# A change to a kernel

A Trainium2 kernel in Tile. Each change is traced through the code before it is run; then its result is given, and at the end why.

## The inputs

From the reference program:

~~~python
D_MODEL = 2048
BATCH = 1
SEQ = 512
DEPTH = 1
CHUNK = 64
PLE_DIM = 256
DN_HEADS = 16
DN_HEAD_DIM = 128
DN_WIDTH = DN_HEADS * DN_HEAD_DIM
SHORT_CONV = 4
CONV_CH = D_MODEL
CONV_KERNEL = 31
N_BRANCHES = 2
EPS = 1e-6
IN_SIZES = (3 * DN_WIDTH,
            DN_WIDTH,
            DN_HEADS,
            DN_HEADS,
            2 * CONV_CH,
            CONV_CH,
            N_BRANCHES * D_MODEL)
IN_COLS = sum(IN_SIZES)
kernel_name = "hybrid_gdn_conformer_streaming_block"
_drawn_inputs = setup_inputs
def setup_inputs(seed: int = 0) -> dict:
    key = jax.random.key(seed)
    ks = jax.random.split(key, 24)
    f32 = jnp.float32
    nrm = lambda k, shape, s: jax.random.normal(k, shape, f32) * s
    gain = lambda k, shape: 1.0 + 0.05 * jax.random.normal(k, shape, f32)
    dt = jnp.exp(jax.random.uniform(ks[7], (DEPTH, DN_HEADS), f32, np.log(1e-3), np.log(1e-1)))
    return {
        "x": nrm(ks[0], (BATCH, SEQ, D_MODEL), 1.0),
        "p": nrm(ks[1], (DEPTH, BATCH, SEQ, PLE_DIM), 1.0),
        "g_pre": gain(ks[2], (DEPTH, D_MODEL)),
        "w_in": nrm(ks[3], (DEPTH, D_MODEL, IN_COLS), D_MODEL ** -0.5),
        "b_gate": nrm(ks[4], (DEPTH, N_BRANCHES * D_MODEL), 0.02),
        "w_conv_qkv": nrm(ks[5], (DEPTH, SHORT_CONV, 3 * DN_WIDTH), SHORT_CONV ** -0.5),
        "a_log": jnp.log(jax.random.uniform(ks[6], (DEPTH, DN_HEADS), f32, 1.0, 16.0)),
        "dt_bias": dt + jnp.log(-jnp.expm1(-dt)),
        "g_dn_out": gain(ks[8], (DEPTH, DN_HEAD_DIM)),
        "w_dw": nrm(ks[9], (DEPTH, CONV_KERNEL, CONV_CH), CONV_KERNEL ** -0.5),
        "b_dw": nrm(ks[10], (DEPTH, CONV_CH), 0.02),
        "ln_g": gain(ks[11], (DEPTH, CONV_CH)),
        "ln_b": nrm(ks[12], (DEPTH, CONV_CH), 0.02),
        "w_br_a": nrm(ks[13], (DEPTH, DN_WIDTH, D_MODEL), DN_WIDTH ** -0.5),
        "w_br_b": nrm(ks[14], (DEPTH, CONV_CH, D_MODEL), CONV_CH ** -0.5),
        "w_out": nrm(ks[15], (DEPTH, D_MODEL, D_MODEL), D_MODEL ** -0.5),
        "g_post": gain(ks[16], (DEPTH, D_MODEL)),
        "w_ple_gate": nrm(ks[17], (DEPTH, D_MODEL, D_MODEL), D_MODEL ** -0.5),
        "w_ple_proj": nrm(ks[18], (DEPTH, PLE_DIM, D_MODEL), PLE_DIM ** -0.5),
        "g_ple": gain(ks[19], (DEPTH, D_MODEL)),
    }
def setup_inputs(seed=0):
    import zlib
    import numpy as np
    out = dict(_drawn_inputs(seed))
    spreads = {}
    factors = {'b_gate': 8.0, 'b_dw': 4.292, 'ln_g': 3.024, 'ln_b': 8.0}
    for name, (base, spread) in spreads.items():
        noise = np.random.default_rng([zlib.crc32(name.encode()), seed]).standard_normal(out[name].shape)
        drawn = base * np.exp(spread * noise) if base else spread * noise
        out[name] = __import__('jax').numpy.asarray(drawn.astype(out[name].dtype))
    for name, factor in factors.items():
        out[name] = (out[name] * factor).astype(out[name].dtype)
    return out
~~~

## The kernel

This version passes the check below. Parts that the changes do not touch are left out, as marked.

~~~python
from collections import deque
from contextlib import ExitStack
import numpy as np
import concourse.bass as bass
import concourse.tile as tile
from concourse import mybir
F32 = mybir.dt.float32
F32R = mybir.dt.float32r
AF = mybir.ActivationFunctionType
ALU = mybir.AluOpType
AX = mybir.AxisListType.X
P = 128
T = 512
NTT = T // P
D = 2048
NK = D // P
NH = 16
CHUNK = 64
EPS = 1e-6
PLE = 256
TAPS = 31
LOP = 23
# ... lines 23 to 28 stand in the diff
GLU_TILE0 = 65
ZB_TILE0 = 97
V_GPRE = 0
V_CONV = V_GPRE + NK
V_DW = V_CONV + QKV_TILES * 4
V_BDW = V_DW + NK * TAPS
V_LNG = V_BDW + NK
V_LNB = V_LNG + NK
V_GDN = V_LNB + NK
# ... lines 38 to 69 left out
def _body(ctx, tc, A, out):
    nc = tc.nc
    PSUM = bass.MemoryType.PSUM
    mm = nc.tensor.matmul
    const = ctx.enter_context(tc.tile_pool(name="const", bufs=1, side="right"))
    rawp = ctx.enter_context(tc.tile_pool(name="rawp", bufs=3, side="right"))
    ring = ctx.enter_context(tc.tile_pool(name="ring", bufs=4))
    hpool = ctx.enter_context(tc.tile_pool(name="hpool", bufs=32))
    slots = ctx.enter_context(tc.tile_pool(name="slots", bufs=21, side="right"))
    small = ctx.enter_context(tc.tile_pool(name="small", bufs=2, side="right"))
    dram = ctx.enter_context(tc.tile_pool(name="dram", bufs=1, space=bass.MemoryType.DRAM))
# ... lines 81 to 84 left out
    nc.gpsimd.memset(half_c, 0.5)
    mhalf_c = const.tile([P, 8], F32, name="mhalf_c")
    nc.gpsimd.memset(mhalf_c, -0.5)
    pin = tc.keep_in_program_order
    def cc(col, n=P):
        return cst[:, col:col + n]
    def vv(col, n=1):
# ... lines 92 to 98 stand in the diff
        src = prep_src.popleft()
        raw = rawp.tile([P, 1024], F32, tag="raw", name="raw", bufs=3)
        nc.sync.dma_start(raw, src)
        for q in range(2):
            rq = raw[:, q * T:(q + 1) * T]
            w = ring.tile([P, 1024], F32R, tag="w", name="w")
# ... lines 105 to 110 stand in the diff
    def next_piece():
        while len(prepped) < 3 and prep_src:
            prep()
        return prepped.popleft()
    jobs = deque()
    active = []
    def spawn(gen, period, key=None):
        active.append([gen, period, period, key])
    def tick():
        for a in list(active):
            a[2] -= 1
            if a[2] <= 0:
                steps = next(a[0], "end")
                if steps == "end":
                    active.remove(a)
                else:
                    a[2] = steps or a[1]
    def finish(key=None):
        while any(key is None or a[3] == key for a in active):
            for a in list(active):
                if (key is None or a[3] == key) and next(a[0], "end") == "end":
                    active.remove(a)
    def run_jobs():
        while jobs:
            jobs.popleft()()
    gps = ctx.enter_context(tc.tile_pool(name="gps", bufs=2, space=PSUM, side="right"))
    def w_in_tile(t):
        return A["w_in"][t]
    def gemm_cm(src, rhs, evac):
        if src is not None:
            prep_src.extend([src[0], src[1]])
        def job():
            ps = gps.tile([P, T], F32, tag="g", name="g")
            for qt in range(4):
                hi, lo = next_piece()
                for kk in range(4):
                    k = qt * 4 + kk
                    rh, rl = rhs[k]
                    wh = hi[:, kk * P:(kk + 1) * P]
                    wl = lo[:, kk * P:(kk + 1) * P]
                    mm(ps, wh, rh, start=(k == 0), stop=False)
                    tick()
                    mm(ps, wh, rl, start=False, stop=False)
                    tick()
                    mm(ps, wl, rh, start=False, stop=(k == NK - 1))
                    tick()
            evac(ps)
        jobs.append(job)
    hT = []
    pe_dram = dram.tile([4, NTT, P, T], F32, name="pe_dram")
    def embed_in():
        pT = []
        for k in range(2):
            pr = slots.tile([P, T], F32, tag="s", name="pr")
            nc.scalar.dma_start(pr, A["pT"][k])
            ph = slots.tile([P, T], F32R, tag="s", name="ph")
            nc.scalar.copy(ph, pr)
            pl = slots.tile([P, T], F32R, tag="s", name="pl")
            nc.vector.tensor_tensor(pl, pr, ph.bitcast(F32), ALU.subtract)
            pT.append((ph, pl))
        return pT
    def embed(j, pT, xps):
        ps = [xps.tile([P, T], F32, tag="xp", name="e_ps") for _ in range(NTT)]
        for k in range(2):
            wh, wl = prepped.popleft()
            lh, ll = pT[k]
            for tt in range(NTT):
                b = slice(tt * P, (tt + 1) * P)
                mm(ps[tt], lh[:, b], wh, start=k == 0, stop=False)
                mm(ps[tt], lh[:, b], wl, start=False, stop=False)
                mm(ps[tt], ll[:, b], wh, start=False, stop=k == 1)
        for tt in range(NTT):
# ... lines 183 to 186 left out
    def load_x():
        with tc.tile_pool(name="xin", bufs=1) as xin, tc.tile_pool(name="xps", bufs=6, space=PSUM) as xps:
# ... lines 189 to 229 left out
    g_dram = dram.tile([2, NTT, 4, P, T], F32, name="g_dram")
    zb_dram = dram.tile([NK, P, T], F32, name="zb_dram")
    def zb_tile(i, src=True):
        def f(ps):
            t = slots.tile([P, T], F32, tag="s", name="zb")
            nc.scalar.activation(t, ps, AF.Silu)
            nc.sync.dma_start(zb_dram[i], t)
# ... lines 237 to 239 left out
    LO, HI = slice(0, 256), slice(256, 512)
    B11, B12, B22, B21 = range(4)
    OPND = {"P1": "A11", "Q5": "S1", "P7": "S3", "P6": "S2", "P3": "S4", "P2": "A12", "Q4": "A22"}
    def stepper(gen, n=1):
        def f(k=None):
            for _ in range(n):
                next(gen, None)
        return f
    def z_phase():
# ... lines 249 to 252 left out
        S = {n: [None] * 4 for n in ("S1", "S2", "S3", "S4")}
# ... lines 254 to 261 left out
        def form():
            for k2 in range(4):
# ... lines 264 to 268 left out
                s1 = slots.tile([P, T], F32, tag="s", name="zsf")
                s3_ = slots.tile([P, T], F32, tag="s", name="zsf")
                both = [(2 * k2 + n, slice(n * 256, n * 256 + 256)) for n in range(2)]
# ... lines 272 to 304 left out
            raw = rawp.tile([P, 1024], F32, tag="raw", name="raw", bufs=3)
# ... lines 306 to 346 left out
        def run(products, side=None):
            ps = {pr: [zps.tile([P, T], F32, tag="z", name="zp") for _ in range(2)] for pr in products}
            for q in range(4):
                for pr in products:
                    for n in range(2):
                        wh, wl = piece()
                        for t in range(2):
                            lh, ll = opnd(OPND[pr], 2 * q + n, t)
                            mm(ps[pr][t], lh, wh, start=q + n == 0, stop=False)
                            mm(ps[pr][t], ll, wh, start=False, stop=False)
                            mm(ps[pr][t], lh, wl, start=False, stop=q == 3 and n == 1)
                    if side:
                        side()
            return ps
        def unit_s(name):
            return slots.tile([P, T], F32, tag="s", name=name)
# ... lines 363 to 378 left out
        gen = form()
# ... lines 380 to 386 left out
        for grp, jp in [(g, n) for g in WZ for n in range(2)]:
            rows = None if grp == "z" else bias_rows(grp, jp)
            ps = run(("P1", "Q5"), stepper(gen, 2))
            s1, s5 = [], []
# ... lines 391 to 399 left out
            u2 = [unit_s("zu") for _ in range(2)]
# ... lines 401 to 419 left out
    def ba_job():
        ps = gps.tile([P, T], F32, tag="g", name="g")
        for qt in range(4):
            hi, lo = next_piece()
            both = hi_lo[id(hi)]
# ... lines 425 to 439 left out
    hd = heads_ctx.enter_context(tc.tile_pool(name="hd", bufs=2))
    wps = heads_ctx.enter_context(tc.tile_pool(name="wps", bufs=2, space=PSUM))
    sps = heads_ctx.enter_context(tc.tile_pool(name="sps", bufs=4, space=PSUM))
    hp1 = heads_ctx.enter_context(tc.tile_pool(name="hp1", bufs=1))
# ... lines 444 to 453 left out
    VP = hp1.tile([P, 8, 2, 64], F32, name="VP")
# ... lines 455 to 461 left out
    def beta_decay(ps):
# ... lines 463 to 466 left out
        for tt in range(NTT):
# ... lines 468 to 536 left out
        blk = hp1.tile([P, P], F32R, name="blk")
# ... lines 538 to 543 left out
        for gi in range(NH // 2):
# ... lines 545 to 552 left out
            pr = wps.tile([P, T], F32, tag="w", name="r_ps")
# ... lines 554 to 556 left out
            ed = hd.tile([P, 2, NTT, 64], F32, tag="W", name="E_mk", bufs=1)
# ... lines 558 to 571 left out
        nc.scalar.activation(y, ps, AF.Copy, scale=vv(w0 + 3))
# ... lines 573 to 577 left out
        def f(ps):
            y = conv4(ps, 16 + h)
            kc = hd.tile([P, T], F32, tag="kc", name="kc", bufs=2)
            nc.scalar.activation(kc, y, AF.Silu)
            kq = hd.tile([P, NTT, 4, 64], F32, tag="kq", name="kq", bufs=4)
            nc.gpsimd.tensor_copy(kq[:, :, 0::3, :], kc.rearrange("p (t x i) -> p t x i", x=2, i=64))
            hstate[h].update(kc=kc, kq=kq)
        return f
    def evac_q(h):
        def f(ps):
            y = conv4(ps, h)
            nc.scalar.activation(hstate[h]["kq"][:, :, 1:3, :], y.rearrange("p (t x i) -> p t x i", x=2, i=64), AF.Silu)
        return f
    def evac_v(h):
        def f(ps):
            y = conv4(ps, 32 + h)
            vc = hd.tile([P, T], F32, tag="vc", name="vc", bufs=2)
            nc.scalar.activation(vc, y, AF.Silu)
            hstate[h].update(vc=vc)
        return f
    def head_scan(g, hh, G):
# ... lines 599 to 605 left out
        S = None
        for c in range(8):
# ... lines 608 to 623 left out
            if c < 7:
# ... lines 625 to 628 left out
                S2 = hd.tile([P, P], F32, tag="S", name="S", bufs=4)
# ... lines 630 to 633 left out
                S = S2
# ... lines 635 to 641 left out
        for tt in range(NTT):
# ... lines 643 to 650 left out
        for tt in range(NTT):
# ... lines 652 to 655 left out
        for tt in range(NTT):
# ... lines 657 to 663 left out
    def group(g):
# ... lines 665 to 671 left out
        W = hd.tile([P, 8, 2, 64], F32, tag="W", name="W", bufs=1)
# ... lines 673 to 762 left out
        for qd in (0, 2, 1, 3):
            r = slice(32 * qd, 32 * qd + 32)
            b, par = 32 * (qd % 2), qd // 2
            dst = VP[r, :, par, b:b + 32]
# ... lines 767 to 770 left out
        py = wps.tile([P, 8, 32], F32, tag="w", name="py")
# ... lines 772 to 807 left out
    u_t = [None] * NK
# ... lines 809 to 813 left out
    waiting = deque()
# ... lines 815 to 817 left out
        def f(ps):
            sg = cpool[0].tile([P, T], F32, tag=cpool[1], name="sg")
            nc.scalar.activation(sg, ps, AF.Sigmoid)
            sg_t[i] = sg
        return f
    def filtered(i, y):
        if not acc:
            acc.append(y)
# ... lines 826 to 828 left out
    def near(held=True):
        if not waiting or len(taken) == NK:
# ... lines 831 to 833 left out
        if ups and held:
            up = ups.tile([P, T], F32, tag="u", name="up")
            nc.scalar.copy(up, u)
# ... lines 837 to 842 left out
    def convs():
        ready = last = None
        while scanning[0] < NH // 2 - 1:
            yield 4
        while len(done) < NK:
            ready = ready or near()
            if not ready:
                if last and len(taken) == NK:
# ... lines 851 to 866 left out
    def side_convs():
        for _ in range(SIDE):
            while not waiting:
# ... lines 870 to 872 left out
            for s in range(1, TAPS):
                pr = s2.tile([P, T], F32, tag="s2", name="pr")
                nc.scalar.activation(pr[:, s:], u[:, 0:T - s], AF.Copy, scale=vv(w0 + TAPS - 1 - s))
                pin(nc.gpsimd.tensor_tensor(y[:, s:], y[:, s:], pr[:, s:], ALU.add))
# ... lines 877 to 879 left out
    def evac_glu_a(i):
        def f(ps):
            sg = sg_t.pop(i)
            nc.vector.tensor_tensor(sg, ps, sg, ALU.mult)
            waiting.append((i, sg))
        return f
    def glu_b(i):
        gemm_cm(w_in_tile(GLU_TILE0 + 16 + i), hT, evac_glu_b(i))
    def glu_a(i):
        gemm_cm(w_in_tile(GLU_TILE0 + i), hT, evac_glu_a(i))
    def glu_pair(i):
        glu_b(i)
        glu_a(i)
# ... lines 893 to 924 stand in the diff
        for h in pair:
            gemm_cm(w_in_tile(16 + h), hT, evac_k(h))
            gemm_cm(w_in_tile(h), hT, evac_q(h))
# ... lines 928 to 934 stand in the diff
    mixed = [[None] * 4 for _ in range(NTT)]
    gate_b = [[None] * 4 for _ in range(NTT)]
    jobs.append(lambda: spawn(convs(), CP, "convs"))
    for i in range(2, 5):
        glu_pair(i)
    run_jobs()
    finish("heads")
    heads_ctx.close()
    s2_ctx = ExitStack()
    lop = s2_ctx.enter_context(tc.tile_pool(name="lop", bufs=LOP))
    s2 = s2_ctx.enter_context(tc.tile_pool(name="s2", bufs=40 - LOP))
    yps = s2_ctx.enter_context(tc.tile_pool(name="yps", bufs=4, space=PSUM))
    ups = s2_ctx.enter_context(tc.tile_pool(name="ups", bufs=2, space=PSUM))
    cpool[:] = [s2, "s2"]
    low_part[0] = nc.gpsimd
    def low(n, name, dt=F32R):
        return lop.tile([P, T], dt, tag="lop", name=name) if n < LOP else s2.tile([P, T], dt, tag="s2", name=name)
    oT = []
    def split_oa():
        for h in range(NH):
            oh = low(2 * h, "oh")
            nc.scalar.copy(oh, o_a[h])
            ol = low(2 * h + 1, "ol")
            pin(nc.gpsimd.tensor_tensor(ol, o_a[h], oh.bitcast(F32), ALU.subtract))
            oT.append((oh, ol))
            yield
    jobs.append(lambda: spawn(side_convs(), 16, "convs"))
    branch_ps = {}
    def branch(W, j, q, lhs, evac, side=None):
        prep_src.extend([W[j, 2 * q], W[j, 2 * q + 1]])
        def job():
            if q == 0:
                branch_ps[j] = [yps.tile([P, T], F32, tag="y", name="yp") for _ in range(NTT)]
            ps = branch_ps[j]
            for k in range(4 * q, 4 * q + 4):
                wh, wl = next_piece()
                if side:
                    side(k)
                for tt in range(NTT):
                    b = slice(tt * P, (tt + 1) * P)
                    lh, ll = lhs[k]
                    mm(ps[tt], lh[:, b], wh, start=k == 0, stop=False)
                    tick()
                    mm(ps[tt], lh[:, b], wl, start=False, stop=False)
                    tick()
                    mm(ps[tt], ll[:, b], wh, start=False, stop=k == NK - 1)
                    tick()
            if q == 3:
                for tt in range(NTT):
                    evac(j, tt, ps[tt])
        jobs.append(job)
    def evac_ya(j, tt, ps):
        nc.vector.tensor_tensor(mixed[tt][j], ps, mixed[tt][j], ALU.mult)
    def load_gate(j):
        for tt in range(NTT):
            mixed[tt][j] = slots.tile([P, T], F32, tag="s", name="gt")
            nc.sync.dma_start(mixed[tt][j], g_dram[0, tt, j])
    ya = [(j, q) for j in range(4) for q in range(4)]
    def next_ya():
        j, q = ya.pop(0)
        if q == 1:
            jobs.append(lambda: load_gate(j))
        branch(A["w_br_a"], j, q, oT, evac_ya)
    for i in range(5, NK):
        glu_pair(i)
        if i == 5:
            jobs.append(lambda: spawn(split_oa(), 40, "oa"))
        if i == 11:
            jobs.append(lambda: finish("oa"))
        if i > 11:
            next_ya()
    uT = [None] * NK
    zb = [None] * NK
    ones = cc(C_ONES)
    def hp(name):
        return hpool.tile([P, T], F32, tag="h", name=name)
    def layer_norm():
        for i in range(NK):
            while i not in done:
                yield
            u_t[i] = hp("ur")
            nc.sync.dma_start(u_t[i], u_dram[i])
            yield 1
        low_part[0] = nc.vector
        pm = ups.tile([P, T], F32, tag="u", name="sum_ps")
        mm(pm, ones, acc[0], start=True, stop=True)
        mean = ups.tile([P, T], F32, tag="u", name="mean_ps")
        nc.scalar.activation(mean, pm, AF.Copy, scale=1.0 / D)
        acc2 = hp("acc2")
        yield 6
        for i in range(NK):
            u = u_t[i]
            pin(nc.vector.tensor_tensor(u, u, mean, ALU.subtract))
            sq = hp("lsq") if i else acc2
# ... lines 1029 to 1032 left out
        pvr = ups.tile([P, T], F32, tag="u", name="var_ps")
        for tt in range(NTT):
            mm(pvr[:, tt:tt + 1], acc2[:, tt * P:(tt + 1) * P], ones[:, 0:1], start=True, stop=True)
        var = lnp.tile([P, NTT], F32, name="var")
        nc.vector.tensor_scalar(var, pvr[:, 0:NTT], 1.0 / D, EPS, ALU.mult, ALU.add)
        rst = lnp.tile([P, NTT], F32, name="rst")
        nc.gpsimd.tensor_tensor(rst, var, mhalf_c[:, 0:NTT], ALU.pow)
# ... lines 1040 to 1077 stand in the diff
    CC = [None] * 8
    Sf = {}
    def sw_split(pool, tag, src):
        hi = pool.tile([P, T], F32R, tag=tag, name="oph")
        nc.scalar.copy(hi, src)
        lo = pool.tile([P, T], F32R, tag=tag, name="opl")
        nc.vector.tensor_tensor(lo, src, hi.bitcast(F32), ALU.subtract)
        return hi, lo
    cm = {}
    def halves(k2):
        for n in range(2):
            yield 2 * k2 + n, slice(n * 256, n * 256 + 256)
    def turned(kk):
        ps = gps.tile([P, T], F32, tag="g", name="tp")
        for tt in range(NTT):
            c = (kk % 4) * P
            nc.tensor.transpose(ps[:, tt * P:(tt + 1) * P], mixed[tt][kk // 4][:, c:c + P], ident)
        return ps
    def combine_low(k2):
        while added[k2 // 2] < NTT:
            yield
        ah = hpool.tile([P, T], F32R, tag="h", name="ah")
        al = hpool.tile([P, T], F32R, tag="h", name="al")
        s3_ = hpool.tile([P, T], F32, tag="h", name="sf")
        for kk, c in halves(k2):
            ps = turned(kk)
            yield 2
            cm[kk] = slots.tile([P, T], F32, tag="s", name="cm")
            nc.scalar.copy(cm[kk], ps)
            nc.scalar.copy(ah[:, c], cm[kk][:, LO])
            nc.vector.tensor_tensor(al[:, c], cm[kk][:, LO], ah[:, c].bitcast(F32), ALU.subtract)
            nc.vector.tensor_tensor(s3_[:, c], cm[kk][:, LO], cm[kk][:, HI], ALU.subtract)
            yield
        AW["A11"][k2] = (ah, al)
        Sf[k2] = s3_
    def combine_high(k2):
        while added[k2 // 2 + 2] < NTT:
            yield
        two = [turned(kk + 8) for kk, _ in halves(k2)]
        yield 2
        s1 = slots.tile([P, T], F32, tag="s", name="sf")
        for ps, (kk, c) in zip(two, halves(k2)):
            CC[kk] = sw_split(hpool, "h", ps)
        yield
        for ps, (kk, c) in zip(two, halves(k2)):
            nc.vector.tensor_tensor(s1[:, c], cm[kk][:, HI], ps[:, HI], ALU.subtract)
        AW["S1"][k2] = sw_split(hpool, "h", s1)
        yield
        for kk, c in halves(k2):
            nc.vector.tensor_tensor(s1[:, c], s1[:, c], cm[kk][:, LO], ALU.subtract)
        AW["S2"][k2] = sw_split(slots, "s", s1)
        yield
        for ps, (kk, c) in zip(two, halves(k2)):
            nc.vector.tensor_tensor(s1[:, c], ps[:, LO], s1[:, c], ALU.add)
# ... lines 1132 to 1160 stand in the diff
    lnp_ctx.close()
    s2_ctx.close()
# ... lines 1163 to 1172 stand in the diff
        return t
    def inv_rms(ss, tag):
        n = ss.shape[1]
        tot = fsm.tile([P, n], F32, name="tot" + tag)
        nc.vector.tensor_reduce(tot, ss, AX, ALU.add)
        nc.vector.tensor_scalar(tot, tot, 1.0 / D, EPS, ALU.mult, ALU.add)
        r = fsm.tile([P, n], F32, name="rms" + tag)
        nc.gpsimd.tensor_tensor(r, tot, mhalf_c[:, 0:n], ALU.pow)
        return r
    WHICH = {"P1": (WO, B11), "P2": (WO, B21), "P3": (WO, B22),
             "Q5": (sums, T1), "P6": (sums, T2), "P7": (sums, T3), "Q4": (sums, T4)}
    entries = deque()
    sources = deque()
    pieces = deque()
    count = [0]
    loads = [0]
    def load(jp, pr, q):
# ... lines 1190 to 1192 left out
            raw = rawp.tile([P, 1024], F32, tag="raw", name="raw", bufs=3)
        else:
            raw = s3.tile([P, 1024], F32, tag="rw", name="rw", bufs=5)
        src, blk = WHICH[pr]
        nc.sync.dma_start(raw, src[jp, blk, q])
        sources.append(raw)
    def split_piece():
# ... lines 1200 to 1203 left out
        for m in range(2):
            if n < 8:
                two.append(ring.tile([P, 1024], F32R, tag="w", name="wsp") if n % 3 < 2 else
                           s3.tile([P, 1024], F32R, tag="wx", name="wsp", bufs=5))
            elif n % 2 == 0:
                two.append(ring.tile([P, 1024], F32R, tag="w", name="wsp"))
            else:
                two.append(s3.tile([P, 1024], F32R, tag="wx", name="wsp", bufs=5))
        hi, lo = two
        nc.scalar.copy(hi, src)
        nc.vector.tensor_tensor(lo, src, hi.bitcast(F32), ALU.subtract)
        pieces.append((hi, lo))
    def next_piece_sw():
        while len(sources) < 5 and entries:
            load(*entries.popleft())
        while len(pieces) < (3 if count[0] < 10 else 4) and sources:
# ... lines 1220 to 1223 left out
    def mms(ps, pr, piece, q, t):
        wh, wl = piece
        for n in range(2):
            kk = 2 * q + n
            c = slice(n * T, n * T + T)
            lh, ll = mix_opnd(OPND[pr], kk, t)
            mm(ps, lh, wh[:, c], start=kk == 0, stop=False)
            mm(ps, ll, wh[:, c], start=False, stop=False)
            mm(ps, lh, wl[:, c], start=False, stop=kk == 7)
    banks = [-1]
    def bank():
# ... lines 1235 to 1237 left out
        return gps.tile([P, T], F32, tag="g", name="f")
    def run(products, side=None):
        ps = {}
        for q in range(4):
            for pr in products:
                piece = next_piece_sw()
                if q == 0:
                    ps[pr] = [bank() for _ in range(2)]
                for t in range(2):
                    mms(ps[pr][t], pr, piece, q, t)
                if side:
                    side()
        return ps
    def snap(home, ps):
        t = unit(home, "snap")
        nc.scalar.copy(t, ps)
        return t
    def add(dst, a, b):
        nc.vector.tensor_tensor(dst, a, b, ALU.add)
        return dst
    def minus(dst, a, b):
        nc.vector.tensor_tensor(dst, a, b, ALU.subtract)
        return dst
    x1 = [[None] * 4 for _ in range(NTT)]
# ... lines 1262 to 1266 left out
    def out_fin(jp, gp):
        def f(tt, n, c):
            j = 2 * jp + n
            junk = unit(S3_, "fjunk")
            nc.scalar.activation(junk, c, AF.Square, accum_out=ssm[:, tt, j:j + 1])
            nc.vector.tensor_tensor(c, c, gp[n], ALU.mult)
            x1[tt][j] = c
        return f
    def mix_opnd(name, kk, t):
        if name in ("A12", "A22"):
            c = (256 if name == "A22" else 0) + t * P
# ... lines 1278 to 1283 left out
    def load_x_again(tts, home):
        xr = {}
        for j in range(4):
            for tt in tts:
                xr[tt, j] = unit(home, "xr")
                nc.sync.dma_start(xr[tt, j], rows(A["x"], tt, j))
        return xr
    def post(tts, xr):
        rm = inv_rms(ssm[:, tts[0]:tts[0] + 2, :], f"m{tts[0]}")
        for j in range(4):
            for n, tt in enumerate(tts):
                nc.vector.scalar_tensor_tensor(x1[tt][j], x1[tt][j], rm[:, n:n + 1], xr.pop((tt, j)), ALU.mult, ALU.add)
            yield
            for k2 in (2 * j, 2 * j + 1):
                ps = bank()
                for n in range(4):
                    k = 2 * k2 + n // 2
                    nc.tensor.transpose(ps[:, n * P:(n + 1) * P], x1[tts[n % 2]][j][:, (k % 4) * P:(k % 4 + 1) * P], ident)
                xh = unit(HP_, "xh", F32R)
                nc.scalar.copy(xh, ps)
                xl = unit(HP_, "xl", F32R)
                nc.vector.tensor_tensor(xl, ps, xh.bitcast(F32), ALU.subtract)
                x1T[k2, tts[0] // 2] = (xh, xl)
                yield
    def drain(gen):
        for _ in gen:
            pass
    for jp, prs in ((0, ("P1", "P7")), (1, ("P1",)), (0, ("P2", "Q5", "P6", "P3", "Q4")), (1, ("Q5", "P6", "P3", "P2", "P7", "Q4"))):
        entries.extend((jp, pr, q) for pr in prs for q in range(4))
    def opening():
# ... lines 1314 to 1320 stand in the diff
    ps = run(("P7",), stepper(gen, 2))
    s7 = [snap(SLOT, x) for x in ps["P7"]]
    ps = run(("P1",), stepper(gen, 2))
    drain(gen)
    s1b = [snap(HP_, x) for x in ps["P1"]]
    ps = run(("P2",))
    for t in range(2):
        fin(t, 0, add(unit(S3_, "c11"), ps["P2"][t], s1[t]))
    ps = run(("Q5",))
    s5 = [snap(S3_, x) for x in ps["Q5"]]
    ps = run(("P6",))
    u2 = [add(s1[t], ps["P6"][t], s1[t]) for t in range(2)]
    d = [minus(unit(S3_, "d"), s5[t], u2[t]) for t in range(2)]
    u3 = [add(u2[t], s7[t], u2[t]) for t in range(2)]
    for t in range(2):
        fin(2 + t, 1, minus(s5[t], s5[t], u3[t]))
    ps = run(("P3",))
    for t in range(2):
        fin(t, 1, add(d[t], ps["P3"][t], d[t]))
    ps = run(("Q4",))
    for t in range(2):
        fin(2 + t, 0, add(u3[t], ps["Q4"][t], u3[t]))
    s1 = s1b
    gp = [bcast_row(A["g_post"], j) for j in (2, 3)]
    fin = out_fin(1, gp)
    ps = run(("Q5",))
    s5 = [snap(SLOT, x) for x in ps["Q5"]]
    xr = load_x_again(LOW, HP_)
    ps = run(("P6",))
    u2 = [add(unit(SLOT, "u2"), ps["P6"][t], s1[t]) for t in range(2)]
    d = [minus(unit(SLOT, "d"), s5[t], u2[t]) for t in range(2)]
    ps = run(("P3",))
    for t in range(2):
        fin(t, 1, add(d[t], ps["P3"][t], d[t]))
    ps = run(("P2",))
    for t in range(2):
        fin(t, 0, add(unit(SLOT, "c11"), ps["P2"][t], s1[t]))
    pgen = post(LOW, xr)
    ps = run(("P7",), stepper(pgen))
    u3 = [add(u2[t], ps["P7"][t], u2[t]) for t in range(2)]
    for t in range(2):
        fin(2 + t, 1, minus(s5[t], s5[t], u3[t]))
    xr = load_x_again(HIGH, SLOT)
    prep_src.extend(A["w_ple_gate"][j, kp] for j in (0, 0, 1, 2) for kp in range(8))
    ps = run(("Q4",), stepper(pgen, 3))
    drain(pgen)
    for t in range(2):
        fin(2 + t, 0, add(u3[t], ps["Q4"][t], u3[t]))
    def gemm_tm(lhs, evac, tts=ALL, side=None):
        ps = {tt: bank() for tt in tts}
        for k in range(NK):
            wh, wl = next_piece()
            if side:
                side(k)
            for tt in tts:
                lh, ll = lhs(k, tt)
                mm(ps[tt], lh, wh, start=k == 0, stop=False)
                mm(ps[tt], lh, wl, start=False, stop=False)
                mm(ps[tt], ll, wh, start=False, stop=k == NK - 1)
        for tt in tts:
            evac(tt, ps[tt])
    e_t4 = [[None] * 4 for _ in range(NTT)]
    def load_e(j):
        for tt in range(NTT):
            e_t4[tt][j] = unit(S3_ if j < 2 else SLOT, "e")
            nc.sync.dma_start(e_t4[tt][j], pe_dram[j, tt])
    held = []
    hold_raw = {}
    def hold(k):
        if k % 2 == 0:
            hold_raw[0] = rawp.tile([P, 1024], F32, tag="raw", name="raw", bufs=3)
# ... lines 1392 to 1395 left out
            w = pool.tile([P, 1024], F32R, tag=tag, name="wh", bufs=bufs)
            hi, lo = w[:, 0:T], w[:, T:]
        else:
            home = S3_ if k == 14 else SLOT
# ... lines 1400 to 1404 left out
        def f(tt, ps):
            e = e_t4[tt][3]
            sg = slots.tile([P, T], F32, tag="s", name="fsg")
            for h in range(2):
                c = slice(h * 256, h * 256 + 256)
                nc.scalar.activation(sg[:, c], ps[:, c], AF.Sigmoid)
                nc.vector.tensor_tensor(e[:, c], sg[:, c], e[:, c], ALU.mult)
                junk = slots.tile([P, T], F32, tag="s", name="fjunk")
                nc.scalar.activation(junk[:, c], e[:, c], AF.Square, accum_out=ssp[:, tt, 3 + h:4 + h])
            nc.vector.tensor_tensor(sg, e, gp, ALU.mult)
            e_t4[tt][3] = sg
        return f
    def ple_evac(j, gp):
        def f(tt, ps):
            sg = slots.tile([P, T], F32, tag="s", name="fsg")
            nc.scalar.activation(sg, ps, AF.Sigmoid)
            s = e_t4[tt][j]
            nc.vector.tensor_tensor(s, sg, s, ALU.mult)
            junk = slots.tile([P, T], F32, tag="s", name="fjunk")
            nc.scalar.activation(junk, s, AF.Square, accum_out=ssp[:, tt, j:j + 1])
            nc.vector.tensor_tensor(s, s, gp, ALU.mult)
        return f
    gp = bcast_row(A["g_ple"], 0)
    load_e(0)
    pgen = post(HIGH, xr)
    gemm_tm(x1_lhs, ple_evac(0, gp), LOW, stepper(pgen))
    for _ in pgen:
        pass
    gemm_tm(x1_lhs, ple_evac(0, gp), HIGH)
    load_e(1)
    gemm_tm(x1_lhs, ple_evac(1, bcast_row(A["g_ple"], 1)))
    load_e(2)
    load_e(3)
    gemm_tm(x1_lhs, ple_evac(2, bcast_row(A["g_ple"], 2)), ALL, lambda k: hold(k) if k < 12 else None)
    last = ple_last(bcast_row(A["g_ple"], 3))
    for k in range(12, NK):
        hold(k)
    for tt in range(NTT):
        ps = bank()
        for k in range(NK):
            wh, wl = held[k]
            lh, ll = x1_lhs(k, tt)
            mm(ps, lh, wh, start=k == 0, stop=False)
            mm(ps, lh, wl, start=False, stop=False)
            mm(ps, ll, wh, start=False, stop=k == NK - 1)
# ... lines 1450 to 1458 left out
def _tm_tiles(w):
    k = w.shape[0] // (2 * P)
    return np.ascontiguousarray(w.reshape(k, 2, P, 4, T).transpose(3, 0, 2, 1, 4).reshape(4, k, P, 2 * T))
def _sw_tiles(w):
    t = w.reshape(2, 4, 2, P, 2, 2, T).transpose(4, 0, 5, 1, 3, 2, 6)
    t = np.stack([t[:, 0, 0], t[:, 0, 1], t[:, 1, 1], t[:, 1, 0]], axis=1)
    return np.ascontiguousarray(t.reshape(2, 4, 4, P, 2 * T))
def _cols(v):
    return v.reshape(-1, P).T
def kernel(**inputs):
    import concourse.bacc as _bacc
    from concourse.bass_utils import run_bass_kernel_spmd as _run
# ... lines 1471 to 1474 left out
    dw = a["w_dw"].reshape(TAPS, NK, P).transpose(2, 1, 0).reshape(P, NK * TAPS)
# ... lines 1476 to 1479 left out
    arrays = {
        "x": np.ascontiguousarray(a["x"]),
        "pT": np.ascontiguousarray(a["p"][0].T.reshape(2, P, T)),
        "vecs": np.ascontiguousarray(vecs),
        "consts": _constants(),
        "w_in": _cm_tiles(w_in, cols),
        "w_z": _sw_tiles(w_in[:, Z_TILE0 * P:(Z_TILE0 + NH) * P]),
        "w_ga": _sw_tiles(w_in[:, 14368:14368 + D]),
# ... lines 1488 to 1494 stand in the diff
        "g_post": np.ascontiguousarray(a["g_post"].reshape(1, D)),
        "g_ple": np.ascontiguousarray(a["g_ple"].reshape(1, D)),
    }
    nc = _bacc.Bacc("TRN2", target_bir_lowering=False, num_devices=1, dynamic_dma_scratch_size=1024)
    feed, aps = {}, {}
    for name, arr in arrays.items():
# ... lines 1501 to 1509 left out
~~~

## The check

Each version is built for the chip and then run in the instruction-level simulator with its race detector on. The run must end, and the outputs must be finite and agree with the reference within bounds. A version can fail by a data race, a semaphore race, a deadlock, NaN or inf, wrong values, a read of memory that it has not written, or a refusal by the build. The simulator fills memory that was never written with NaN and refuses most reads of bytes that still belong to an earlier tile. Tile gives a tile its slot at its first write; tiles of one tag take their slots in the order in which the code first writes them, while other ready work may be reordered; a deadlock over slots is found when the kernel is built.

## Change 1, to the kernel above

~~~diff
--- before.py
+++ after.py
@@ -23,6 +23,7 @@
 HP = 4
 CP = 10
 SIDE = 2
+PRE = 7
 QKV_TILES = 48
 Z_TILE0 = 48
 BA_TILE = 64
@@ -92,7 +93,7 @@
         return vec[:, col:col + n]
     prep_src = deque()
     prepped = deque()
-    low_part = [nc.vector]
+    low_part = deque([nc.vector])
     def prep():
         if not prep_src:
             return
@@ -105,6 +106,7 @@
             hi, lo = w[:, 0:T], w[:, T:]
             nc.scalar.copy(hi, rq)
             low_part[0].tensor_tensor(lo, rq, hi.bitcast(F32), ALU.subtract)
+            low_part.rotate(-1)
             hi_lo[id(hi)] = w.rearrange("p (s c) -> p s c", s=2)
             prepped.append((hi, lo))
     hi_lo = {}
@@ -893,32 +895,38 @@
     WO = A["w_out"]
     T1, T2, T3, T4 = range(4)
     sums = dram.tile([2, 4, 4, P, 1024], F32, name="wo_sums")
-    def presum():
+    sums_b = dram.tile([2, 4, 4, P, 1024], F32, name="wb_sums")
+    def presum(W, total):
         for jp in range(2):
             for q in range(4):
-                cs = [slice(n * T, n * T + T) for n in range(2)]
-                a = [slots.tile([P, T], F32, tag="s", name="wsum") for n in range(2)]
-                def take(t, blk, add):
-                    for n in range(2):
-                        nc.gpsimd.dma_start(t[n], WO[jp, blk, q][:, cs[n]], **(dict(accum_op=ALU.add) if add else {}))
-                        yield
-                def give(t, m):
-                    for n in range(2):
-                        nc.gpsimd.dma_start(sums[jp, m, q][:, cs[n]], t[n])
-                        yield
-                yield from take(a, B11, False)
-                b = [slots.tile([P, T], F32, tag="s", name="wsum") for n in range(2)]
-                yield from take(b, B12, False)
-                yield from take(a, B12, True)
-                yield from take(b, B22, True)
-                yield from give(a, T1)
-                yield from give(b, T3)
-                yield from take(a, B22, True)
-                yield 24
-                yield from give(a, T2)
-                yield from take(a, B21, True)
-                yield 24
-                yield from give(a, T4)
+                for n in range(2):
+                    c = slice(n * T, n * T + T)
+                    a, b = [slots.tile([P, T], F32, tag="s", name="wsum") for _ in range(2)]
+                    def take(t, blk, **add):
+                        nc.gpsimd.dma_start(t, W[jp, blk, q][:, c], **add)
+                    def give(t, m):
+                        nc.gpsimd.dma_start(total[jp, m, q][:, c], t)
+                    ADD = dict(accum_op=ALU.add)
+                    take(a, B11)
+                    yield
+                    take(b, B12)
+                    yield 2 * PRE
+                    take(a, B12, **ADD)
+                    yield
+                    take(b, B22, **ADD)
+                    yield 2 * PRE
+                    give(a, T1)
+                    yield
+                    give(b, T3)
+                    yield 2 * PRE
+                    take(a, B22, **ADD)
+                    yield 3 * PRE
+                    give(a, T2)
+                    yield 3 * PRE
+                    take(a, B21, **ADD)
+                    yield 3 * PRE
+                    give(a, T4)
+                    yield
     rest = deque([lambda i=i: zb_tile(i) for i in range(FILL, NK)] + [f for i in range(2) for f in (lambda i=i: glu_b(i), lambda i=i: glu_a(i))])
     for g in range(NH // 2):
         pair = (2 * g, 2 * g + 1)
@@ -928,7 +936,8 @@
             gemm_cm(w_in_tile(32 + h), hT, evac_v(h))
         jobs.append(lambda g=g: spawn(group(g), HP, "heads"))
         if g == 0:
-            jobs.append(lambda: spawn(presum(), 13, "presum"))
+            jobs.append(lambda: spawn(presum(A["w_br_b"], sums_b), PRE, "presum"))
+            jobs.append(lambda: spawn(presum(WO, sums), PRE, "presum"))
         for _ in range(2):
             if rest:
                 rest.popleft()()
@@ -1040,38 +1049,62 @@
         dg = hp("dg")
         for tt in range(NTT):
             nc.vector.tensor_scalar(dg[:, tt * P:(tt + 1) * P], ident, rst[:, tt:tt + 1], None, ALU.mult)
-        for i in range(3):
+        for i in order[:3]:
             load_zb(i)
         yield 12
         rstd = ups.tile([P, T], F32, tag="u", name="rstd_ps")
         mm(rstd, ones, dg, start=True, stop=True)
         yield 6
-        for i in range(NK):
+        for n, i in enumerate(order):
             u = u_t[i]
             pin(nc.vector.tensor_tensor(u, u, rstd, ALU.mult))
             nc.scalar.activation(u, u, AF.Silu, scale=vv(V_LNG + i), bias=vv(V_LNB + i))
             yield 6
-            if i + 3 < NK:
-                load_zb(i + 3)
+            if n + 3 < NK:
+                load_zb(order[n + 3])
             nc.vector.tensor_tensor(u, u, zb[i], ALU.mult)
-            uh = low(0, "uh")
-            nc.scalar.copy(uh, u)
-            ul = low(LOP if i < 33 - LOP else 0, "ul")
-            nc.vector.tensor_tensor(ul, u, uh.bitcast(F32), ALU.subtract)
-            uT[i] = (uh, ul)
+            if i < 8:
+                if i % 2 == 0:
+                    ua[i // 2] = low(0, "uh"), low(0, "ul")
+                c = slice((i % 2) * 256, (i % 2) * 256 + 256)
+                uh, ul = [x[:, c] for x in ua[i // 2]]
+                nc.scalar.copy(uh, u[:, LO])
+                nc.vector.tensor_tensor(ul, u[:, LO], uh.bitcast(F32), ALU.subtract)
+            else:
+                uT[i] = sw_split(s2 if i == 15 else lop, "s2" if i == 15 else "lop", u)
             yield 6
+        low_part.append(nc.gpsimd)
+        for k2 in range(4):
+            s1, s3_ = [slots.tile([P, T], F32, tag="s", name="usf") for _ in range(2)]
+            both = list(halves(k2))
+            for dst, x, a, y, b, op, name in ((s1, 0, HI, 8, HI, ALU.subtract, "S1"), (s1, -1, None, 0, LO, ALU.subtract, "S2"),
+                                              (s3_, 0, LO, 0, HI, ALU.subtract, "S3"), (s1, -1, None, 8, LO, ALU.add, "S4")):
+                for kk, c in both:
+                    nc.vector.tensor_tensor(dst[:, c], dst[:, c] if a is None else u_t[kk + x][:, a], u_t[kk + y][:, b], op)
+                yield 5
+                uS[name][k2] = sw_split(*((s2, "s2") if name in ("S1", "S2") else (hpool, "h")), dst)
+                yield 6
     def load_zb(i):
         zb[i] = hp("zb")
         nc.sync.dma_start(zb[i], zb_dram[i])
+    order = [k + 8 * n for k in range(8) for n in range(2)]
+    ua = [None] * 4
+    uS = {n: [None] * 4 for n in ("S1", "S2", "S3", "S4")}
     norm = layer_norm()
     jobs.append(lambda: spawn(norm, 4, "norm"))
     while ya:
         next_ya()
     added = [0] * 4
-    def evac_yb(j, tt, ps):
-        gt = gate_b[tt][j]
-        nc.vector.tensor_tensor(gt, ps, gt, ALU.mult)
-        m = mixed[tt][j]
+    SLOT, HP_, S2_, LO_ = (slots, "s"), (hpool, "h"), (s2, "s2"), (lop, "lop")
+    def unit(home, name, dt=F32):
+        return home[0].tile([P, T], dt, tag=home[1], name=name)
+    def gate_in(home, tts, j):
+        for tt in tts:
+            gate_b[tt][j] = unit(home, "gb")
+            nc.sync.dma_start(gate_b[tt][j], g_dram[1, tt, j])
+    def fin_b(tt, j, c):
+        gt, m = gate_b[tt][j], mixed[tt][j]
+        nc.vector.tensor_tensor(gt, c, gt, ALU.mult)
         nc.vector.tensor_tensor(m, m, gt, ALU.add)
         added[j] += 1
     AW = {n: [None] * 4 for n in ("A11", "S1", "S2", "S3", "S4")}
@@ -1132,29 +1165,116 @@
         AW["S4"][k2] = sw_split(slots, "s", s1)
         yield
     def split_mixed():
-        for part, k2 in ((combine_low, 0), (combine_low, 1), (combine_high, 0), (combine_high, 1),
-                         (combine_low, 2), (combine_low, 3), (combine_high, 2), (combine_high, 3)):
-            yield from part(k2)
+        for part in (combine_low, combine_high):
+            for k2 in range(4):
+                yield from part(k2)
     def split_s3():
         for k2 in range(4):
             AW["S3"][k2] = sw_split(s3, "s3", Sf.pop(k2))
             yield
-    def load_gate_b(j):
-        for tt in range(NTT):
-            gate_b[tt][j] = s2.tile([P, T], F32, tag="s2", name="gb")
-            nc.sync.dma_start(gate_b[tt][j], g_dram[1, tt, j])
-    def wanted(k):
-        while uT[min(k + 1, NK - 1)] is None:
+    WB = A["w_br_b"]
+    WHICH_B = {"P1": (WB, B11), "P2": (WB, B21), "P3": (WB, B22),
+               "Q5": (sums_b, T1), "P6": (sums_b, T2), "P7": (sums_b, T3), "Q4": (sums_b, T4)}
+    def wanted(kk):
+        while uT[kk + 8] is None:
             next(norm)
-    mix = split_mixed()
-    for n, j in enumerate((0, 2, 1, 3)):
+    def b_opnd(name, kk, t):
+        if name in ("A12", "A22"):
+            c = (256 if name == "A22" else 0) + t * P
+            return [x[:, c:c + P] for x in uT[kk + 8]]
+        c = (kk % 2) * 256 + t * P
+        return [x[:, c:c + P] for x in (ua if name == "A11" else uS[name])[kk // 2]]
+    b_banks = [0]
+    def b_bank():
+        b_banks[0] += 1
+        if (b_banks[0] - 1) % 6 < 4:
+            return yps.tile([P, T], F32, tag="y", name="yp")
+        return gps.tile([P, T], F32, tag="g", name="yg")
+    def b_job(jp, products, done_, gates=(), first=False):
         for q in range(4):
-            if q == 1:
-                jobs.append(lambda j=j: load_gate_b(j))
-            branch(A["w_br_b"], j, q, uT, evac_yb, wanted if n == 0 else None)
-        if n == 0:
-            jobs.append(lambda: finish())
-            jobs.append(lambda: spawn(mix, 10, "mix"))
+            for pr in products:
+                W, blk = WHICH_B[pr]
+                prep_src.append(W[jp, blk, q])
+        def job():
+            for g_ in gates:
+                gate_in(*g_)
+            ps = {pr: [b_bank() for _ in range(2)] for pr in products}
+            for q in range(4):
+                for n in range(2):
+                    kk = 2 * q + n
+                    if first:
+                        wanted(kk)
+                for pr in products:
+                    for n in range(2):
+                        kk = 2 * q + n
+                        wh, wl = next_piece()
+                        for t in range(2):
+                            lh, ll = b_opnd(OPND[pr], kk, t)
+                            mm(ps[pr][t], lh, wh, start=kk == 0, stop=False)
+                            tick()
+                            mm(ps[pr][t], ll, wh, start=False, stop=False)
+                            tick()
+                            mm(ps[pr][t], lh, wl, start=False, stop=kk == 7)
+                            tick()
+            done_(ps)
+        jobs.append(job)
+    LOW, HIGH = (0, 1), (2, 3)
+    b_u = [dict() for _ in range(2)]
+    def snap_b(home, ps):
+        t = unit(home, "bsnap")
+        nc.scalar.copy(t, ps)
+        return t
+    def tt_b(dst, a, b, op):
+        nc.vector.tensor_tensor(dst, a, b, op)
+        return dst
+    def branch_b():
+        mix = split_mixed()
+        def p1(jp, ps):
+            b_u[jp]["s1"] = [snap_b(HP_, x) for x in ps["P1"]]
+        def p2(jp, ps):
+            for t in range(2):
+                fin_b(t, 2 * jp, tt_b(unit(HP_, "bc"), ps["P2"][t], b_u[jp]["s1"][t], ALU.add))
+        def q5(jp, ps):
+            b_u[jp]["s5"] = [snap_b(HP_ if jp == 0 else LO_, x) for x in ps["Q5"]]
+        def p6(jp, ps):
+            u = b_u[jp]
+            home = HP_ if jp == 0 else LO_
+            s1 = u.pop("s1")
+            u["u2"] = [tt_b(unit(home, "bu"), ps["P6"][t], s1[t], ALU.add) for t in range(2)]
+            u["d"] = [tt_b(unit(home, "bd"), u["s5"][t], u["u2"][t], ALU.subtract) for t in range(2)]
+        def p7(jp, ps):
+            u = b_u[jp]
+            s5 = u.pop("s5")
+            for t in range(2):
+                tt_b(u["u2"][t], ps["P7"][t], u["u2"][t], ALU.add)
+                fin_b(2 + t, 2 * jp + 1, tt_b(s5[t], s5[t], u["u2"][t], ALU.subtract))
+        def p3(jp, ps):
+            for t, d in enumerate(b_u[jp].pop("d")):
+                fin_b(t, 2 * jp + 1, tt_b(d, ps["P3"][t], d, ALU.add))
+        def q4(jp, ps):
+            for t, u2 in enumerate(b_u[jp].pop("u2")):
+                fin_b(2 + t, 2 * jp, tt_b(u2, ps["Q4"][t], u2, ALU.add))
+        def first(jp):
+            def f(ps):
+                p1(jp, ps)
+                p2(jp, ps)
+            return f
+        def with_(fn, jp):
+            return lambda ps: fn(jp, ps)
+        b_job(0, ("P1", "P2"), first(0), [(SLOT, LOW, 0)], True)
+        b_job(1, ("P1",), with_(p1, 1))
+        b_job(1, ("P2",), with_(p2, 1), [(SLOT, LOW, 2)])
+        jobs.append(lambda: finish("norm"))
+        for jp in range(2):
+            b_job(jp, ("Q5",), with_(q5, jp))
+            b_job(jp, ("P6",), with_(p6, jp))
+            b_job(jp, ("P7",), with_(p7, jp), [(LO_, HIGH, 2 * jp + 1)])
+            b_job(jp, ("P3",), with_(p3, jp), [(LO_, LOW, 2 * jp + 1)])
+            b_job(jp, ("Q4",), with_(q4, jp), [(LO_, HIGH, 2 * jp)])
+            if jp == 0:
+                jobs.append(lambda: spawn(mix, 9, "mix"))
+        return mix
+    mix = branch_b()
     lnp_ctx = ExitStack()
     lnp = lnp_ctx.enter_context(tc.tile_pool(name="lnp", bufs=1))
     run_jobs()
@@ -1163,10 +1283,8 @@
     s3 = ctx.enter_context(tc.tile_pool(name="s3", bufs=20))
     fps = ctx.enter_context(tc.tile_pool(name="fps", bufs=6, space=PSUM))
     fsm = ctx.enter_context(tc.tile_pool(name="fsm", bufs=1))
-    LOW, HIGH, ALL = (0, 1), (2, 3), (0, 1, 2, 3)
-    SLOT, HP_, S3_ = (slots, "s"), (hpool, "h"), (s3, "s3")
-    def unit(home, name, dt=F32):
-        return home[0].tile([P, T], dt, tag=home[1], name=name)
+    ALL = (0, 1, 2, 3)
+    S3_ = (s3, "s3")
     def bcast_row(src, j, home=S3_):
         t = unit(home, "grow")
         nc.scalar.dma_start(t, src[:, j * T:(j + 1) * T].broadcast_to([P, T]))
@@ -1314,7 +1432,7 @@
         yield from split_s3()
         yield from mix
     gen = opening()
-    ps = run(("P1",), stepper(gen))
+    ps = run(("P1",), stepper(gen, 2))
     s1 = [snap(S3_, x) for x in ps["P1"]]
     gp = [bcast_row(A["g_post"], j) for j in (0, 1)]
     fin = out_fin(0, gp)
@@ -1488,7 +1606,7 @@
         "w_gb": _sw_tiles(w_in[:, 14368 + D:14368 + 2 * D]),
         "b_gate": np.ascontiguousarray(a["b_gate"].reshape(1, 2 * D)),
         "w_br_a": _tm_tiles(a["w_br_a"]),
-        "w_br_b": _tm_tiles(a["w_br_b"]),
+        "w_br_b": _sw_tiles(a["w_br_b"]),
         "w_out": _sw_tiles(a["w_out"]),
         "w_ple_gate": _tm_tiles(a["w_ple_gate"]),
         "w_ple_proj": _tm_tiles(a["w_ple_proj"])[:, 0],
~~~

### Trace

1. The hunks, in order.
   - `PRE = 7` is added. `low_part` becomes a deque, rotated once per `prep` half.
   - `presum(W, total)` is rewritten to work on one column half at a time. A new DRAM tile `sums_b` [2,4,4,128,1024] is added, and the generator is spawned twice with period 7. It uses tag "s" (21 slots).
   - `layer_norm` walks `order` (0,8,1,9,...). It writes `ua`, `uT[8..15]` and `uS`, using tags "lop", "s2", "h" and "s".
   - `evac_yb` becomes `fin_b`. `unit`, `SLOT` and `HP_` move earlier, and `S2_` and `LO_` are new.
   - `split_mixed` runs all lows, then all highs.
   - Branch b becomes seven-product `b_job`s. Their banks come from `yps` (4) and `gps` (2).
   - `finish()` becomes `finish("norm")`, and mix is spawned with period 9.
   - The opening uses `stepper(gen, 2)`. `w_br_b` is packed by `_sw_tiles`.

2. `low_part`. With one element `rotate(-1)` changes nothing, and `low_part[0] = nc.gpsimd` still works on a deque. Later `[vector, gpsimd]` alternate. The operands `lo`, `rq` and `hi` are all in SBUF, which GpSimd may reach; the Trainium skill's PSUM page bars it only from PSUM. Nothing is wrong here.

3. `presum`. Does it form the same sums? a = B11, then +B12 (T1), +B22 (T2), +B21 (T4); b = B12+B22 (T3). These are the same four sums as in the removed code. The accumulating DMAs go through `nc.gpsimd`, as the Trainium skill's DMA page requires for accumulate. They touch the same tile in traced order, so Tile makes each wait.

   Is it finished before `sums_b` is read, now that `finish()` is gone? One half costs 7+14+7+14+7+14+21+21+21+7 = 133 ticks, and sixteen halves cost 2128. Seven more groups of at least six jobs at 48 ticks give 2016. The glu pairs and branch a follow with well over a thousand more. Every give is therefore traced before the first read by `("Q5",)`. This closes.

4. Algebra of branch b. `uS` S1 is `u_t[kk][HI] - u_t[kk+8][HI]`, S2 subtracts `u_t[kk][LO]`, S3 is LO minus HI of the low half, and S4 adds `u_t[kk+8][LO]` to S2. `combine_high` and `combine_low` form the same expressions. The entry with `a` None uses `dst` and never indexes `x = -1`. `halves` and `sw_split` are bound before the second `run_jobs()`. `p2`, `p6`, `p7`, `p3` and `q4` follow the output code's recombination. Shapes fit: `[x[:, c:c+P]]` is 128 columns and a weight half is 512.

5. Operand readiness in the first job. `wanted(kk)` steps `norm` until `uT[kk+8]` is set. `order` places kk before kk+8, so `ua[kk // 2]`'s half is written first. For q = 0 the wait covers uT[8] and uT[9], and for q = 3 uT[14] and uT[15]. S operands are first read by Q5, after `finish("norm")`. Every operand has its writer traced earlier.

6. PSUM banks. Pairs go y,y,g repeating: P1(0) y, P2(0) y, P1(1) g, P2(1) y, Q5(0) y, P6(0) g, P7 y, P3 y, Q4 g, Q5(1) y, P6(1) y, P7(1) g. Does mix's `turned` meet a job that holds both `gps` banks? Mix starts before Q5(1). Its eight transposes fall at ticks 9, 20, 31, 42, 53, 64, 75 and 86, and the last copy at 88. Q5(1) and P6(1) span 96 ticks. P7(1) takes the banks afterwards, so there is no clash.

7. Slots, tag "s" (21). While S is formed: mixed 16, gates 2, `usf` 2, a total of 20. In the opening, the fullest point is the S4 split of k2=2: mixed 4, S2/S4 12, cm 2, s1 1, s7 2, which is 21. It fits exactly.

8. Tag "h" (32). Mix's lows during jp 1 give S3/S4 16, s1 2, A11 8, Sf 4: 30. In the opening `split_s3` pops Sf first, and then A11 8, CC 16 and S1 8 reach 32; the second P1 ends A11's use before `s1b`. This holds too.

9. Tag "lop" (23). `ua` is four pairs from `low(0, ...)`, 8 tiles. `uT[8]` to `uT[14]` are seven pairs, 14. That makes 22, within 23. After P1(1) `ua` is released, and the jp 1 units (s5, u2, d, gates, 8 at most) fit beside 14.

10. Tag "s2". The pool is `bufs=40 - LOP`, and `LOP = 23` is not changed, so it has 17 slots. Who writes into it?
    - `uT[i] = sw_split(s2 if i == 15 else lop, ...)` takes two tiles, hi and lo, for i = 15.
    - `sw_split(*((s2, "s2") if name in ("S1", "S2") ...` takes two tiles per name per k2: for k2 = 0 four, after k2 = 1 eight, after k2 = 3 sixteen.

    In all that is 2 + 16 = 18 tiles for 17 slots. Is any released before the eighteenth, the lo of S2 at k2 = 3?
    - `uT[15]` is read as A12 by P2 and as A22 by Q4 of both jp, so it lives to Q4(1).
    - S1 tiles are read by Q5(0) and again by Q5(1).
    - S2 tiles are read by P6(0) and P6(1).

    No early release exists: `finish("norm")` traces all eighteen before Q5(0).

11. Could reordering let Q5(1) run first and free an S1 tile? P6(0) at kk = 6 and 7 reads the eighteenth tile through `mm(ps[pr][t], ll, wh, ...)`, so its weight piece in `ring` (tag "w", 4 slots) cannot be released. Ring tiles are first written in code order, and Q5(1)'s pieces stand behind those of P6(0), P7(0), P3(0) and Q4(0). The eighteenth tile thus waits for Q5(1), Q5(1) for the ring, the ring for P6(0) and P3(0), and these for the eighteenth tile. That is a closed cycle, on every schedule. The total need, 22 + 18, equals 40, but the split at 23 leaves the spare slot in the wrong pool.

12. Weighing. Sums, algebra, PSUM and the other tags hold on the printed lines. The "s2" count is one too many, and it does not depend on timing. A slot cycle is found when the kernel is built, so it comes before any numerical result. The forecast is a deadlock over the "s2" slots at the lo part of S2 for k2 = 3.

Verdict before the run: it deadlocks (chance of passing: 6 in 100).

### Result

The version deadlocked.

~~~text
DeadlockException: Deadlock detected!
Tile opl_18131 (needed by I-18132, InstTensorTensor from kernel.py::1117) is waiting for a slot of tag 's2' of pool 's2' (bufs=17); all of that tag's slots are held by oph_17769, oph_17796, oph_17813, oph_17894, oph_17911, oph_17988, oph_18013, oph_18090, oph_18129, opl_17771, opl_17798, opl_17815, opl_17896, opl_17913, opl_17990, opl_18015, opl_18092.
Tile yg_18397 (needed by I-18407, InstMatmult from kernel.py::1213) is waiting for a slot of tag 'g' of pool 'gps' (bufs=2); all of that tag's slots are held by yg_18115, yg_18116.
Tile w_18421 (needed by I-18422, InstTensorCopy from kernel.py::107) is waiting for a slot of tag 'w' (without tag= or offset=, a tile's tag is its name) of pool 'ring' (bufs=4); all of that tag's slots are held by w_18375, w_18378, w_18401, w_18404.
Tile raw_18493 (needed by I-18494, InstDMACopy from kernel.py::102) is waiting for a slot of tag 'raw' (without tag= or offset=, a tile's tag is its name) of pool 'rawp' (bufs=3); all of that tag's slots are held by raw_18419, raw_18439, raw_18459.
If the tiles on a line above must be live at the same time, raise bufs= for their tag or give some of them another tag.
  line 1623, in kernel: with tile.TileContext(nc) as tc:
~~~

## Trying a fix

Step 10 already found this fault: opl_18131 is the lo of S2 at k2 = 3, the eighteenth tile for tag "s2" with bufs=17. `LOP = 23` gives "lop" one slot more than the 22 of step 9; a repair can move that slot, keeping the total of 40. The "yg", "w" and "raw" waits follow from this one.

~~~diff
--- before.py
+++ after.py
@@ -20,5 +20,5 @@
 PLE = 256
 TAPS = 31
-LOP = 23
+LOP = 22
 HP = 4
 CP = 10
~~~

"s2" gets 18 slots for its 2 + 16 tiles, and "lop" keeps 22 for 8 + 14. After `ua` ends, eight remain for s5, u2, d and two gates, an exact fit. `split_oa` now puts ten tiles into "s2" instead of nine, leaving eight for the convolutions as before. The space total is unchanged. The risks are the exact counts, a use of `LOP` in left-out lines, and a clash in "h", "s" or "gps" that the first deadlock hid. Chance of passing: 73 in 100.

The patched version passed the check.

The run confirms that 18 slots in "s2" and 22 in "lop" suffice for the build and the simulated run; the patched version was not run on a chip. The patch cures the fault and gives up only the spare slot of "lop". The other place to mend is the `sw_split` of `uT[15]`: with `LOP = 23`, one of its two halves could go to "lop". That the "yg", "w" and "raw" waits follow is likely, not shown line by line.

## Why change 1 failed

Tiles of one tag that must live together need a slot each in their own pool, and free space in another pool does not help. `bufs=40 - LOP` ties the two pools to a fixed sum. Before the change `low(LOP if i < 33 - LOP else 0, "ul")` sent ten `ul` tiles to "s2" and the other 22 tiles of `uT` to "lop". That left seven slots of "s2" for the gate tiles.

On a chip. The build stops while the instructions are being ordered, so no program exists and nothing reaches a chip.

The trace in hindsight. The count in step 10 decided it, and the tile that it named is the one without a slot. Step 11 closes the cycle through `ring`. The run stopped P6 of jp 0 likely earlier, at a bank: P1 of jp 1 likely keeps both `gps` banks because its `bsnap` tiles come after those of S4 in tag "h". That wait closes on the same missing tile. Step 9's 22 is exactly what the patched version gives "lop". With it the counts for tags "s" and "h" in steps 7 and 8 led to no deadlock, though the passing run confirms no single number in them.

To carry over. When a change moves long-lived operand tiles between pools of a fixed combined size, count the tiles that live together for each pool apart, up to their last reader in code order; a total that equals the sum of the pools is not enough.
